# A change to a kernel

A Trainium2 kernel in Tile. Each change is traced through the code before it is run; then its result is given, and at the end why.

## The inputs

From the reference program:

~~~python
D_MODEL = 1024
BATCH = 1
SEQ = 256
DEPTH = 1
HEAD_DIM = 64
HEADS_DIFF = 4
HEADS_MOBA = 8
N_HEADS_TOTAL = HEADS_DIFF + HEADS_MOBA
DIFF_WIDTH = HEADS_DIFF * 2 * HEAD_DIM
MOBA_WIDTH = HEADS_MOBA * HEAD_DIM
MIX_WIDTH = DIFF_WIDTH + MOBA_WIDTH
IN_PROJ_WIDTH = 3 * MIX_WIDTH
DIFF_Q_BLOCK = 128
MOBA_BLOCK = 256
MOBA_TOPK = 3
MOBA_Q_CHUNK = 16
NUM_BUCKETS = 32
MAX_DISTANCE = 2048
N_GROUPS = 4
EXPERTS_PER_GROUP = 8
N_EXPERTS = N_GROUPS * EXPERTS_PER_GROUP
EXPERTS_PER_TOKEN = 2
EXPERT_HIDDEN = 256
DISPATCH_CHUNK = 256
RMS_EPS = 1e-6
NEG_INF = -1e30
DEPTH_2 = 2
N_MIXERS = 2
NORM_EPS = 1e-6
D_RNN = 128 * round(4 * D_MODEL / (3 * 128))
LRU_BLOCKS = 16
LRU_BLOCK = D_RNN // LRU_BLOCKS
LRU_C = 8.0
CONV_WIDTH = 4
FOX_HEADS = 16
FOX_HEAD_DIM = D_MODEL // FOX_HEADS
QUERY_BLOCK = 128
PEER_HEADS = 8
PEER_KEYS = 128
PEER_EXPERTS = PEER_KEYS * PEER_KEYS
PEER_TOPK = 16
PEER_QDIM = 256
PEER_HALF = PEER_QDIM // 2
TOKEN_CHUNK = 128
def setup_inputs(seed=0):
    out = dict(first_inputs(seed))
    for name, value in second_inputs(seed + 1).items():
        if name != "x":
            out[name + "_2"] = value
    return out
def setup_inputs(seed=0):
    import zlib
    import numpy as np
    out = dict(_drawn_inputs(seed))
    spreads = {}
    factors = {'lambda_q1': 8.0,
     'moba_q_g': 3.332,
     'moba_k_g': 3.183,
     'l0_mix_norm_g_2': 2.948,
     'l0_lru_conv_b_2': 3.394,
     'l0_lru_ra_b_2': 8.0,
     'l0_lru_ri_b_2': 8.0,
     'l0_ffn_norm_g_2': 4.503,
     'l0_ffn_mod_b_2': 5.556,
     'l1_mix_norm_g_2': 8.0,
     'l1_mix_mod_b_2': 8.0,
     'l1_fox_f_b_2': 2.713,
     'l1_fox_q_norm_g_2': 8.0,
     'l1_fox_k_norm_g_2': 8.0,
     'l1_ffn_norm_g_2': 4.882,
     'l1_ffn_mod_b_2': 6.735}
    for name, (base, spread) in spreads.items():
        noise = np.random.default_rng([zlib.crc32(name.encode()), seed]).standard_normal(out[name].shape)
        drawn = base * np.exp(spread * noise) if base else spread * noise
        out[name] = __import__('jax').numpy.asarray(drawn.astype(out[name].dtype))
    for name, factor in factors.items():
        out[name] = (out[name] * factor).astype(out[name].dtype)
    return out
~~~

## The kernel

This version passes the check below. Parts that the changes do not touch are left out, as marked.

~~~python
import math
from contextlib import ExitStack
import concourse.bass as bass
import concourse.tile as tile
from concourse import mybir
F32 = mybir.dt.float32
F32R = mybir.dt.float32r
BF16 = mybir.dt.bfloat16
I32 = mybir.dt.int32
U32 = mybir.dt.uint32
AF = mybir.ActivationFunctionType
ALU = mybir.AluOpType
AX = mybir.AxisListType
PSUM = bass.MemoryType.PSUM
DRAM = bass.MemoryType.DRAM
P = 128
T = 256
D = 1024
EPS = 1e-6
NEG = -1e30
def view(x, offset, ap):
    return bass.AP(tensor=x.tensor, offset=x.offset + offset, ap=ap)
# ... lines 23 to 29 left out
class Kern:
    def __init__(self, ctx, tc, io):
        self.ctx, self.tc, self.nc, self.io = ctx, tc, tc.nc, io
        nc = self.nc
        self.cp = ctx.enter_context(tc.tile_pool(name="cp", bufs=1))
        self.sp = ctx.enter_context(tc.tile_pool(name="sp", bufs=2))
        self.pt = ctx.enter_context(tc.tile_pool(name="pt", bufs=2, space=PSUM))
# ... lines 37 to 41 left out
    def consts(self):
# ... lines 43 to 46 left out
        self.ident = cp.tile([P, P], F32, name="ident")
        nc.vector.tensor_scalar(self.ident, jp, 0.0, None, op0=ALU.is_equal)
# ... lines 49 to 57 left out
    def pool(self, ctx, name, bufs=1, **kw):
        return ctx.enter_context(self.tc.tile_pool(name=name, bufs=bufs, reuse_waits="tile", **kw))
    def stream(self, ctx, slots):
        self.wp = self.pool(ctx, "wp", slots)
        self.hp = self.pool(ctx, "hp")
    def raw(self, n=2048):
        return self.wp.tile([P, 2048], F32, tag="w", name="w")[:, :n]
    def load(self, src, n=2048):
        v = self.raw(n)[:src.shape[0]]
        if len(src.shape) == 3:
            v = v[:, :src.shape[1] * src.shape[2]].rearrange("p (a b) -> p a b", a=src.shape[1])
        self.nc.sync.dma_start(v, src)
        return v
# ... lines 71 to 79 left out
        for _ in self.rsqrt_steps(*a):
# ... lines 81 to 104 left out
    def norm_T(self, scale, bias=None, parts=True, h=None, ws=None):
# ... lines 106 to 122 left out
        if parts:
            hi = self.hp.tile([P, 8, T], F32R, tag="hi", name="hi")
            lo = self.hp.tile([P, 8, T], F32R, tag="lo", name="lo")
# ... lines 126 to 128 left out
            ps = self.pt.tile([P, 2, 2, P], F32, tag="tr", name="n_tr")
# ... lines 130 to 150 left out
    def col(self, src, name, n=8):
# ... lines 152 to 154 left out
class Stream:
    def __init__(self, K, srcs, ahead=3, raw=3, count=None):
        self.K, self.srcs, self.ahead, self.done, self.out = K, srcs, ahead, 0, {}
        self.raw, self.loaded, self.count = raw, [], count or 2 * len(srcs)
    def load(self, upto):
        while len(self.loaded) < min(upto, len(self.srcs)):
            src = self.srcs[len(self.loaded)]
            self.loaded.append(src(self.K) if callable(src) else self.K.load(src, 2048))
# ... lines 163 to 171 left out
    def prep(self, upto):
        while self.done < min(upto, self.count):
            j = self.done
            self.load(j // 2 + self.raw)
# ... lines 176 to 179 left out
    def first(self, n):
        self.lows = []
        for j in range(n):
            x = self.half(j)
            self.out[j] = self.parts(x)
            self.K.nc.scalar.activation(self.out[j][0], x, AF.Copy)
            self.lows.append(x)
            self.done += 1
    def low(self):
        if self.lows:
            j = self.done - len(self.lows)
            hi, lo = self.out[j]
            self.K.nc.vector.tensor_sub(lo, self.lows.pop(0), hi.bitcast(F32))
# ... lines 193 to 195 left out
def attend(K, aw, S, units):
    nc = K.nc
    def unit(halves, t, diff, finish):
        nk = P * (t + 1)
        Pr = aw.tile([P, 2, 256], F32, tag="Pr", name="Pr", bufs=3)
        sm = aw.tile([P, 2], F32, tag="sme", name="sme", bufs=3)
# ... lines 202 to 204 left out
        def biased(r):
            Sb[r] = aw.tile([P, 256], F32, tag="Sb", name="Sb", bufs=2)
            mx[r] = aw.tile([P, 1], F32, tag="mx", name="mx", bufs=4)
            nc.vector.tensor_tensor_reduce(out=Sb[r][:, :nk], in0=S[r][:, :nk], in1=halves[r][2], scale=-1.0, scalar=-NEG,
                                           op0=ALU.add, op1=ALU.min, accum_out=mx[r])
# ... lines 210 to 223 left out
        if diff is not None:
# ... lines 225 to 227 left out
            nc.vector.scalar_tensor_tensor(Pr[:, 0, :nk], Pr[:, 0, :nk], rc[:, 0:1], Pr[:, 1, :nk], op0=ALU.mult, op1=ALU.add)
        else:
            nc.scalar.activation(Pr[:, 0, :nk], Pr[:, 0, :nk], AF.Copy, scale=rc[:, 0:1])
# ... lines 231 to 233 left out
        tr = K.pt.tile([P, 2, 2, P], F32, tag="tr", name="ptr")
        for r in range(nr):
            for j in range(t + 1):
                nc.tensor.transpose(tr[:, r, j, :], Pr[:, r, j * P:(j + 1) * P], K.ident)
        yield
        PT = aw.tile([P, 2, 2, P], F32, tag="PT", name="PT", bufs=2)
        nc.scalar.activation(PT[:, :nr, :t + 1], tr[:, :nr, :t + 1], AF.Copy)
        yield
        yield from finish(PT)
    todo, live = list(units), []
# ... lines 244 to 252 left out
def steps(g, n=1):
    for _ in range(n):
# ... lines 255 to 262 left out
def finish_rows(go, done, pr, s0, s1):
# ... lines 264 to 271 left out
    for _ in pr:
        pass
def residual(K, acc, gate):
    nc = K.nc
    for t in range(2):
        for h in range(2):
            xs = K.x[t][:, h * 512:(h + 1) * 512]
            if gate is None:
                nc.vector.tensor_add(xs, acc[t][h], xs)
            else:
                g = K.raw(512)
                nc.vector.tensor_mul(g, acc[t][h], gate[:, h * 512:(h + 1) * 512])
                (nc.gpsimd if t else nc.vector).tensor_tensor(out=xs, in0=g, in1=xs, op=ALU.add)
def block1_attention(K):
    nc, io, sp, cp, tc = K.nc, K.io, K.sp, K.cp, K.tc
    with ExitStack() as ctx:
        ap_ = K.pool(ctx, "at")
        aw = K.pool(ctx, "aw", 2)
        w_in, w_out, W = io["w_in"], io["w_out"], 3072
        order = ((0, "qd", 0), (1, "kd", 1), (2, "vd", None), (3, "qm", 2), (4, "km", 3), (5, "vm", None))
        ws = Stream(K, [view(w_in, c * 512 + 4 * k4 * W, [[8 * W, P], [W, 4], [1, 512]]) for c, _, _ in order for k4 in range(2)])
        g1 = K.col(io["norm1_g"], "g1")
        ws.load(2)
# ... lines 295 to 297 left out
        for i, n in enumerate(("diff_q_g", "diff_k_g", "moba_q_g", "moba_k_g")):
            for r in range(2):
                nc.gpsimd.dma_start(gq[64 * r:64 * r + 64, i:i + 1], view(io[n], 0, [[1, 64], [1, 1]]))
        gsub = ap_.tile([P, 1], F32, name="gsub")
        nc.gpsimd.dma_start(gsub, view(io["diff_sub_g"], 0, [[1, P], [1, 1]]))
        tmp = K.raw(1024)
        lr = tmp[:1, 640:896].rearrange("p (a b) -> p a b", a=4)
        for i, n in enumerate(("lambda_q1", "lambda_q2", "lambda_k1", "lambda_k2")):
# ... lines 306 to 315 left out
        _, hi, lo, _ = K.norm_T(g1, ws=ws)
# ... lines 317 to 319 left out
        def tables():
            nc.vector.tensor_scalar(anti, ja, 0.0, None, op0=ALU.is_equal)
            ptb = K.pt.tile([P, 512], F32, tag="tr", name="ptb")
# ... lines 323 to 333 left out
            pg = K.pt.tile([P, 512], F32, tag="tr", name="pg")
# ... lines 335 to 347 left out
            nc.vector.tensor_scalar(lam1, lam1, -(0.8 - 0.6), None, op0=ALU.add)
            yield
            plam = K.pt.tile([P, 512], F32, tag="tr", name="plam")
            nc.tensor.matmul(plam[:, 0:1], K.ones[0:1, :], lam1, start=True, stop=True)
            nc.vector.tensor_copy(nlam, plam[:, 0:1])
            tb0 = [K.raw(1536).rearrange("p (a b) -> p a b", a=6) for _ in range(2)]
            for i in range(2):
                nc.sync.dma_start(tb0[i], view(gd, 6 * i * 383, [[1, P], [383, 6], [1, 256]]))
            yield
            yield
            for j in range(6):
                pf = K.pt.tile([P, 512], F32, tag="tr", name="pf")
                nc.tensor.matmul(pf, anti, tb0[j // 3][:, 2 * (j % 3):2 * (j % 3) + 2, :], start=True, stop=True)
                nc.scalar.activation(tb.rearrange("p a b -> p (a b)")[:, 512 * j:512 * j + 512], pf, AF.Copy)
# ... lines 362 to 365 left out
        def post(ps, name, gi, pool):
            if gi is None:
                nc.scalar.activation(vv[name][0], ps[0], AF.Copy)
# ... lines 369 to 383 left out
            for t in range(2):
                qn = aw.tile([P, 8, 64], F32, tag=f"qn{t}", name="qn", bufs=1)
# ... lines 386 to 389 left out
            for t in range(2):
                tr = pool.tile([P, 4, P], F32, tag="acc", name="qtr")
                for i in range(4):
                    nc.tensor.transpose(tr[:, i, :], res[t][:, 2 * i:2 * i + 2, :], K.ident)
                o = qk[name][:, :, t * P:(t + 1) * P]
                if t == 0:
                    nc.scalar.activation(o, tr, AF.Copy, scale=gq[:, gi:gi + 1])
                    yield
                else:
                    nc.vector.tensor_scalar(o, tr, gq[:, gi:gi + 1], None, op0=ALU.mult)
        def chunk(i, pool, hook):
            ps = [pool.tile([P, 512], F32, tag="acc", name="acc") for _ in range(2)]
            for j in range(4):
                w = ws.get(4 * i + j)
                for t in range(2):
                    for k in range(2):
                        kk = 2 * j + k
                        K.mm3(ps[t], (hi[:, kk, t * P:(t + 1) * P], lo[:, kk, t * P:(t + 1) * P]),
# ... lines 408 to 411 left out
        with ExitStack() as c1:
# ... lines 413 to 418 left out
            for i in range(3):
                nxt = chunk(i, acc, early)
                for g in (pend,):
                    for _ in g:
# ... lines 423 to 425 left out
        for g in (pend, tabs):
            for _ in g:
# ... lines 428 to 432 left out
        def diff_done(c, t):
            def f(PT):
                o = K.pt.tile([P, P], F32, tag="tr", name="do")
# ... lines 436 to 440 left out
                nc.scalar.activation(yd[t][:, c, :], o, AF.Copy)
# ... lines 442 to 455 left out
                tr = K.pt.tile([P, 4, P], F32, tag="tr", name="dtr")
                for i in range(4):
                    nc.tensor.transpose(tr[:, i, :], yn[:, i, :], K.ident)
                yield
                q = slice(t * P, (t + 1) * P)
                nc.scalar.activation(mhi[:, 0:4, q], tr, AF.Copy, scale=gsub)
                nc.vector.scalar_tensor_tensor(mlo[:, :, q], tr, gsub, mhi[:, 0:4, q].bitcast(F32), op0=ALU.mult, op1=ALU.subtract)
            return f
        def moba_done(c, t):
            def f(PT):
                o = K.pt.tile([P, P], F32, tag="tr", name="mo")
# ... lines 467 to 489 left out
        with ExitStack() as c2:
# ... lines 491 to 497 left out
            for i in range(3, 6):
                nxt = chunk(i, accB, late)
                for _ in pend:
# ... lines 501 to 503 left out
            for _ in pend:
                pass
            wo = Stream(K, [view(w_out, 2 * j * P * D, [[D, P], [P * D, 2], [1, D]]) for j in range(4)], ahead=2)
            wo.load(2)
# ... lines 508 to 511 left out
        finish_rows(go, done, project(K, acc, wo, mixT, 8), 28, 34)
        residual(K, acc, None)
CAP = 32
def block1_moe(K):
    nc, io, sp, tc = K.nc, K.io, K.sp, K.tc
    with ExitStack() as ctx:
        mp = ctx.enter_context(tc.tile_pool(name="mp", bufs=1, reuse_waits="tile"))
        mw = ctx.enter_context(tc.tile_pool(name="mw", bufs=2, reuse_waits="tile"))
        pm = ctx.enter_context(tc.tile_pool(name="pm", bufs=2, space=PSUM, reuse_waits="tile"))
        g2 = K.col(io["norm2_g"], "g2")
        rg = mp.tile([P, 8, 4], F32, name="rg")
        nc.scalar.dma_start(rg, view(io["router_group"], 0, [[32, P], [4, 8], [1, 4]]))
        re = mp.tile([P, 4, 8, 8], F32, name="re")
        nc.scalar.dma_start(re, view(io["router_expert"], 0, [[64, P], [8 * D, 4], [8, 8], [1, 8]]))
        iot = mp.tile([P, 256], F32, name="iot")
        nc.gpsimd.iota(iot, pattern=[[1, 256]], base=0, channel_multiplier=0, allow_small_or_imprecise_dtypes=True)
        slotp = mp.tile([P, 8], F32, name="slotp")
        nc.gpsimd.iota(slotp, pattern=[[P, 8]], base=0, channel_multiplier=1, allow_small_or_imprecise_dtypes=True)
        md = mod_steps(K, ctx, "l0_mix", [pm.tile([P, 512], F32, tag="gu", name="md") for i in range(2)], 8)
        steps(md, 3)
        h = mp.tile([P, 8, T], F32, name="h")
        _, _, _, xp = K.norm_T(g2, parts=False, h=h)
        steps(md, 2)
        rw = mp.tile([P, 8, 36], F32, name="rw")
        nc.vector.tensor_copy(rw[:, :, 0:4], rg)
        nc.vector.tensor_copy(rw[:, :, 4:].rearrange("p k (g e) -> p k g e", g=4), re.rearrange("p g k e -> p k g e"))
        xs_ = K.hp.tile([P, 2, 8, P], F32, tag="hi", name="xs")
        L = mp.tile([P, 2, 36], F32, name="L")
        Lg = mp.tile([P, 2, 8], F32, name="Lg")
# ... lines 541 to 543 left out
        pl = pm.tile([P, 512], F32, tag="sm", name="pl", bufs=1)
# ... lines 545 to 547 left out
        nc.scalar.activation(LT, pl[:36, :T], AF.Copy)
        pl = K.pt.tile([P, 2, 36], F32, tag="tr", name="plT")
        for t in range(2):
            nc.tensor.transpose(pl[:, t, :], LT[:, t * P:(t + 1) * P], K.ident[:36, :36])
# ... lines 552 to 554 left out
        gm = mp.tile([P, 2, 8], F32, name="gm")
        gi = mp.tile([P, 2, 8], U32, name="gi")
# ... lines 557 to 559 left out
        ex = mp.tile([P, 2, 4], F32, name="ex")
        nc.vector.tensor_sub(ex, L[:, :, 0:4], gm[:, :, 0:1].to_broadcast([P, 2, 4]))
        nc.scalar.activation(ex, ex, AF.Exp)
        pg = mp.tile([P, 2], F32, name="pg")
        nc.vector.reduce_sum(pg, ex, axis=AX.X)
        nc.vector.reciprocal(pg, pg)
        gf = mp.tile([P, 2], F32, name="gf")
        nc.vector.tensor_copy(gf, gi[:, :, 0])
        pen = mp.tile([P, 2, 4], F32, name="pen")
        nc.vector.tensor_tensor(out=pen, in0=iot[:, None, 0:4].to_broadcast([P, 2, 4]), in1=gf[:, :, None].to_broadcast([P, 2, 4]),
                                op=ALU.not_equal)
        nc.vector.tensor_scalar(pen, pen, NEG, None, op0=ALU.mult)
        ME = mp.tile([P, 2, 32], F32, name="ME")
        nc.vector.tensor_tensor(out=ME.rearrange("p t (g e) -> p t g e", g=4), in0=L[:, :, 4:].rearrange("p t (g e) -> p t g e", g=4),
                                in1=pen[:, :, :, None].to_broadcast([P, 2, 4, 8]), op=ALU.add)
        ev = mp.tile([P, 2, 8], F32, name="ev")
        ei = mp.tile([P, 2, 8], U32, name="ei")
        for t in range(2):
            nc.vector.max(out=ev[:, t, :], in_=ME[:, t, :])
            nc.vector.max_index(out=ei[:, t, :], in_max=ev[:, t, :], in_values=ME[:, t, :])
        ef = mp.tile([P, 2, 2], F32, name="ef")
        nc.vector.tensor_copy(ef, ei[:, :, 0:2])
        wt = mp.tile([P, 2, 2], F32, name="wt")
        e1 = mp.tile([P, 2], F32, name="e1")
        nc.vector.tensor_sub(e1, ev[:, :, 1], ev[:, :, 0])
        nc.scalar.activation(e1, e1, AF.Exp)
        den = mp.tile([P, 2], F32, name="den")
        nc.vector.tensor_scalar(den, e1, 1.0, None, op0=ALU.add)
        nc.vector.reciprocal(den, den)
        nc.vector.tensor_mul(wt[:, :, 0], den, pg)
        nc.vector.tensor_mul(wt[:, :, 1], wt[:, :, 0], e1)
        oh = mp.tile([P, 2, 2, 32], F32, name="oh")
        for t in range(2):
            for c in range(2):
                nc.vector.tensor_scalar(oh[:, t, c, :], iot[:, 0:32], ef[:, t, c:c + 1], None, op0=ALU.is_equal)
        M = mp.tile([P, 2, 32], F32, name="M")
        nc.vector.tensor_add(M, oh[:, :, 0, :], oh[:, :, 1, :])
        pp = pm.tile([P, 2, 32], F32, tag="sm", name="pp", bufs=1)
        nc.tensor.matmul(pp[:, 0, :], K.strict, M[:, 0, :], start=True, stop=True)
        nc.tensor.matmul(pp[:, 1, :], K.strict, M[:, 1, :], start=True, stop=False)
        nc.tensor.matmul(pp[:, 1, :], K.ones, M[:, 0, :], start=False, stop=True)
        pq = mp.tile([P, 2, 2, 32], F32, name="pq")
        nc.vector.tensor_tensor(out=pq, in0=oh, in1=pp[:, :, None, :].to_broadcast([P, 2, 2, 32]), op=ALU.mult)
        pos = mp.tile([P, 2, 2], F32, name="pos")
        nc.vector.reduce_sum(pos, pq, axis=AX.X)
        over = mp.tile([P, 2, 2], F32, name="over")
        nc.vector.tensor_scalar(over, pos, float(CAP), None, op0=ALU.is_ge)
        slot = mp.tile([P, 2, 2], F32, name="slot")
        nc.vector.scalar_tensor_tensor(slot, ef, float(CAP), pos, op0=ALU.mult, op1=ALU.add)
        nc.vector.scalar_tensor_tensor(slot, over, 1e6, slot, op0=ALU.mult, op1=ALU.add)
        po = pm.tile([P, 512], F32, tag="sm", name="po", bufs=1)
        nc.tensor.matmul(po[:1, :4], K.ones[:, 0:1], over, start=True, stop=True)
        nover = mp.tile([1, 1], F32, name="nover")
        nc.vector.reduce_sum(nover, po[:1, :4], axis=AX.X)
# ... lines 614 to 657 stand in the diff
        def build_oh(g):
            o = mp.tile([P, 2, 256], F32, name=f"OH{g}", tag="OH", bufs=2)
            for t in range(2):
                f = mw.tile([P, 256], F32, tag="ohf", name="ohf")
                nc.vector.tensor_scalar(f, iot, sg[:, g, t, 0:1], None, op0=ALU.is_equal)
                nc.vector.scalar_tensor_tensor(o[:, t, :], iot, sg[:, g, t, 1:2], f, op0=ALU.is_equal, op1=ALU.add)
            return o
        XG = {}
        def gather_part(g, o, k):
            if k == 0:
                XG[g] = mp.tile([P, 2, 8, P], F32, name=f"XG{g}", tag="XG", bufs=3)
            ps = pm.tile([P, 2, 256], F32, tag="y", name="gx")
            for kk in range(2):
                for t in range(2):
                    nc.tensor.matmul(ps[:, kk, :], xs_[:, t, k + kk, :], o[:, t, :], start=t == 0, stop=t == 1)
            for kk in range(2):
                dst, src, gain = XG[g][:, :, k + kk, :], ps[:, kk, :].rearrange("p (a b) -> p a b", a=2), g2[:, k + kk:k + kk + 1]
                if k % 4:
                    nc.scalar.activation(dst, src, AF.Copy, scale=gain)
                else:
                    nc.vector.tensor_scalar(dst, src, gain, None, op0=ALU.mult)
        o0 = build_oh(0)
        for k in range(0, 8, 2):
            gather_part(0, o0, k)
        SW = mp.tile([P, 2, 2, T], F32, name="SW")
        for i, src in enumerate((slot, wt)):
            ps = K.pt.tile([P, 2, 2, P], F32, tag="tr", name="swp")
            for c in range(2):
                for t in range(2):
                    nc.tensor.transpose(ps[:, c, t, :], src[:, t, c:c + 1].to_broadcast([P, P]), K.ident)
            nc.scalar.activation(SW[:, i].rearrange("p c (a b) -> p c a b", a=2), ps, AF.Copy)
        YS, CW = {}, {}
# ... lines 690 to 695 stand in the diff
            x = XG[i // 2][:, i % 2]
            gu = pm.tile([P, 512], F32, tag="gu", name="gu")
            for j, n in enumerate(("w_gate", "w_up")):
                for k in range(8):
                    for r in range(4):
                        s = r * CAP
                        nc.tensor.matmul(gu[s:s + CAP, j * 256:j * 256 + 256], x[:, k, s:s + CAP], W[n, r][:, k, :],
                                         start=k == 0, stop=k == 7, tile_position=(0, s))
            sl = mw.tile([P, 256], F32, tag="sl", name="sl")
            nc.scalar.activation(sl, gu[:, 0:256], AF.Silu)
            hid = mw.tile([P, 2, P], F32, tag="hid", name="hid")
            nc.vector.tensor_mul(hid, sl.rearrange("s (p k) -> s k p", k=2), gu[:, 256:].rearrange("s (p k) -> s k p", k=2))
            f = mw.tile([P, 2, T], F32, tag="cwf", name="cwf")
            CW[i] = mw.tile([P, T], F32, tag="cw", name="cw", bufs=4)
            nc.vector.scalar_tensor_tensor(f, SW[:, 0], slotp[:, i:i + 1], SW[:, 1], op0=ALU.is_equal, op1=ALU.mult)
            nc.vector.tensor_add(CW[i], f[:, 0, :], f[:, 1, :])
            return W, hid
        def expert_out(i, W, hid):
            ps = K.pt.tile([P, 2, P], F32, tag="tr", name="htr")
            for k in range(2):
                nc.tensor.transpose(ps[:, k, :], hid[:, k, :], K.ident)
            hT = mw.tile([P, 2, P], F32, tag="hidT", name="hidT")
            nc.scalar.activation(hT, ps, AF.Copy)
            YS[i] = XG[i // 2][:, i % 2].rearrange("p a b -> p (a b)")
            for h_ in range(2):
                y = pm.tile([P, 512], F32, tag="y", name="y")
                for k in range(2):
                    for r in range(4):
                        s = r * CAP
                        nc.tensor.matmul(y[s:s + CAP, :], hT[:, k, s:s + CAP], W["w_down", r][:, k, h_ * 512:h_ * 512 + 512],
                                         start=k == 0, stop=k == 1, tile_position=(0, s))
                if h_:
                    nc.scalar.activation(YS[i][:, 512:], y, AF.Copy)
                else:
                    nc.vector.tensor_copy(YS[i][:, :512], y)
        def combine(i):
            for t in range(2):
                for h_ in range(2):
                    ps = pm.tile([P, 512], F32, tag="sm" if h_ else "cb", name="cb", bufs=1)
# ... lines 735 to 740 stand in the diff
            if g < 3 and j == 0:
                o = build_oh(g + 1)
            cur = expert_in(i)
            if g < 3:
                for k in range(4 * j, 4 * j + 4, 2):
                    gather_part(g + 1, o, k)
            if i > 1:
                combine(i - 2)
            if prev:
                expert_out(i - 1, *prev)
            prev = cur
        combine(6)
        expert_out(7, *prev)
        combine(7)
def mod_setup(K):
    nc, io = K.nc, K.io
    K.c = K.col(io["c_2"], "c")
    nc.scalar.activation(K.c, K.c, AF.Silu)
def mod_steps(K, ctx, name, banks, ahead=2):
    nc, io = K.nc, K.io
    w, b = io[name + "_mod_w_2"], io[name + "_mod_b_2"]
    acc = K.pool(ctx, "md_" + name).tile([P, 768], F32, name="macc")
    cols = K.md[name] = K.cp.tile([P, 4, 8], F32, name="mc_" + name)
    d = K.md_rows[name] = K.dp.tile([3, D], F32, name="md_" + name)
    nc.gpsimd.dma_start(cols[:, 3, :], view(io[name + "_norm_g_2"], 0, [[8, P], [1, 8]]))
    for j in range(4):
        for o, at, n in ((0, 512 * j, 512), (512, 2 * D + 256 * j, 256)):
            nc.gpsimd.dma_start(acc[32 * j:32 * j + 32, o:o + n], view(b, at, [[0, 32], [1, n]]))
    srcs = [view(w, k * 3 * D, [[24 * D, P], [1, 2 * D]]) for k in range(8)]
    srcs += [view(w, k * 3 * D + 2 * D, [[24 * D, P], [3 * D, 2], [1, D]]) for k in range(0, 8, 2)]
    def run():
        pieces = []
        for i in range(len(srcs)):
            while len(pieces) < min(i + 1 + ahead, len(srcs)):
                pieces.append(K.load(srcs[len(pieces)]))
            v = pieces[i]
            for k in (i,) if i < 8 else (2 * i - 16, 2 * i - 15):
                n, x = (512, v) if i < 8 else (256, v[:, k % 2, :])
                for j in range(4):
                    nc.tensor.matmul(banks[i // 8][32 * j:32 * j + 32, :n], K.c[:, k:k + 1].to_broadcast([P, 32]), x[:, n * j:n * j + n],
                                     start=k == 0, stop=k == 7, tile_position=(0, 32 * j))
            if i % 8 == 7 or i == len(srcs) - 1:
                o, n, to = (0, 512, 0) if i < 8 else (512, 256, 2 * D)
                nc.vector.tensor_add(acc[:, o:o + n], banks[i // 8][:, :n], acc[:, o:o + n])
                nc.gpsimd.dma_start(view(d, to, [[n, 4], [1, n]]), acc[0:P:32, o:o + n])
            if i == 9:
                nc.gpsimd.dma_start(cols[:, 0:2, :], view(d, 0, [[8, P], [D, 2], [1, 8]]))
                nc.gpsimd.tensor_tensor(out=cols[:, 2, :], in0=cols[:, 1, :], in1=cols[:, 3, :], op=ALU.mult)
                nc.gpsimd.tensor_tensor(out=cols[:, 2, :], in0=cols[:, 2, :], in1=cols[:, 3, :], op=ALU.add)
# ... lines 790 to 794 left out
def gate_rows(K, name, gate):
    K.nc.sync.dma_start(gate, view(K.md_rows[name], 2 * D, [[0, P], [1, D]]))
    return gate
RN, LB, NB = 1408, 88, 16
AH, SL = 3, 9
ORDER = tuple((k, "xxxxgggggg"[:i].count(k)) for i, k in enumerate("xxxxgggggg"))
EARLY = 5
LK = 96
def lru(K):
    nc, io, sp, tc = K.nc, K.io, K.sp, K.tc
    with ExitStack() as ctx:
# ... lines 806 to 808 left out
        W = 2 * RN
        CH = 4 * LB
        pieces = {"x": lambda n: [view(io["l0_lru_in_w_2"], n * CH + 4 * k4 * W, [[8 * W, P], [W, 4], [1, CH]]) for k4 in range(2)],
                  "g": lambda n: [view(io["l0_lru_in_w_2"], RN + 256 * n, [[8 * W, P], [W, 8], [1, min(256, RN - 256 * n)]])]}
# ... lines 813 to 817 left out
        ws.load(2)
        sA, sB = mod_cols(K, "l0_mix")
        prm = lp.tile([P, LB], F32, name="prm")
        nc.gpsimd.dma_start(prm[0:64, :], view(io["l0_lru_conv_w_2"], 0, [[LB, 64], [1, LB]]))
        for i, n in enumerate(("conv_b", "ra_b", "ri_b", "lambda")):
            nc.gpsimd.dma_start(prm[64 + 16 * i:80 + 16 * i, :], view(io[f"l0_lru_{n}_2"], 0, [[LB, 16], [1, LB]]))
        gw = lp.tile([LK, 2, NB, LB], F32, name="gw")
        xcs = [lp.tile([LK, 4, T], F32, name=f"xc{i}") for i in range(2)]
        _, hi, lo, _ = K.norm_T(sA, sB, ws=ws)
# ... lines 827 to 829 left out
        for i, n in enumerate(("ra_w", "ri_w")):
            nc.gpsimd.dma_start(gw[:LB, i], view(io[f"l0_lru_{n}_2"], 0, [[LB, LB], [LB * LB, NB], [1, LB]]))
# ... lines 832 to 834 left out
        def params():
            pp = K.pt.tile([P, P], F32, tag="tr", name="prt")
            nc.tensor.transpose(pp[:LB, :], prm, K.ident)
# ... lines 838 to 846 left out
            nc.vector.scalar_tensor_tensor(la, e[:, 1], -4.0, e[:, 0], op0=ALU.mult, op1=ALU.add)
# ... lines 848 to 853 left out
        def chunk(i, pool, hooks):
            ps = [pool.tile([P, CH], F32, tag="acc", name="lacc", bufs=4) for _ in range(2)]
            for j in range(4):
                w = ws.get(first["x", i] + j)
                for k in range(2):
                    for t in range(2):
                        kk = 2 * j + k
                        K.mm3(ps[t], (hi[:, kk, t * P:(t + 1) * P], lo[:, kk, t * P:(t + 1) * P]),
# ... lines 862 to 864 left out
            nc.scalar.activation(rows[:, 0], ps[0], AF.Copy)
            nc.vector.tensor_copy(rows[:, 1], ps[1])
            return rows
        def chunk_T(i, pool, hooks):
            n = min(2, RN // P - 2 * i)
            ps = pool.tile([P, 2, T], F32, tag="acc", name="gacc", bufs=2 if acc else 4)
            for m in range(n):
                w = ws.get(first["g", i] + m)
                for k in range(8):
                    K.mm3(ps[:, m, :], [z[:, k, :] for z in w], (hi[:, k, :], lo[:, k, :]), k == 0, k == 7)
# ... lines 875 to 878 left out
        def turn(rows, half):
            tr = K.pt.tile([LB, 2, 2, P], F32, tag="tr", name="ltr")
            for b in range(2):
                for t in range(2):
                    nc.tensor.transpose(tr[:, b, t, :], rows[:, t, (2 * half + b) * LB:(2 * half + b + 1) * LB], K.ident)
            return tr.rearrange("p b t q -> p b (t q)")
        def post_x(rows, c):
# ... lines 886 to 888 left out
            for half in range(4):
                if half >= 2:
                    for s in range(1, 4):
                        for b in range(2):
                            m = 2 * (half - 2) + b
                            wi = (3 - s) * 16 + 4 * c + m
                            nc.vector.scalar_tensor_tensor(xc[:LB, m, s:], trs[half - 2][:, b, :T - s], pc[:, wi:wi + 1], xc[:LB, m, s:], op0=ALU.mult, op1=ALU.add)
# ... lines 896 to 906 left out
            for half in range(3):
                for b in (2 * half - 2, 2 * half - 1):
                    if b >= 0:
                        n = 4 * c + b
                        for i, dst in enumerate((rt, it)):
                            nc.scalar.activation(dst[:, b, :], gs[b][:, i, :], AF.Tanh, bias=hb[:, i, n:n + 1], scale=0.5)
                for b in (2 * half, 2 * half + 1):
                    if b < 4:
                        g = lg[0].tile([LB, 2, T], F32, tag="tr", name="lg")
# ... lines 916 to 919 left out
            nc.vector.scalar_tensor_tensor(rt, rt, 1.0, la[:, q, None].to_broadcast([LB, 4, T]), op0=ALU.add, op1=ALU.mult)
            nc.vector.scalar_tensor_tensor(it, it, 1.0, xc[:LB], op0=ALU.add, op1=ALU.mult)
# ... lines 922 to 926 left out
            a2 = lw.tile([LB, 4, T], F32, tag="a2", name="a2", bufs=1)
            nc.vector.tensor_mul(a2, rt, rt)
            nc.vector.scalar_tensor_tensor(th, a2, 1.0, th, op0=ALU.add, op1=ALU.mult)
# ... lines 930 to 936 left out
            nc.vector.tensor_tensor_scan(f(hc), f(rt), f(th), 0.0, op0=ALU.mult, op1=ALU.add)
# ... lines 938 to 944 left out
            for _ in range(1):
                yield
            rows_in[0] += 4 * LB
        def post_g(ps, i):
            n = ps.shape[1]
            y = lw.tile([P, 2, T], F32, tag="gel", name="gel", bufs=3)[:, :n]
# ... lines 951 to 956 left out
            h, l = (lw.tile([P, 2, T], F32R, tag="y" + r, name="y" + r, bufs=3)[:, :n] for r in ("hi", "lo"))
            nc.scalar.activation(h, y, AF.Copy)
# ... lines 959 to 963 left out
        def out(n=1):
            while acc and n and outs[0] in ready:
                k = outs[0]
                h, l = ready.pop(k)
                w = wo.get(k)
# ... lines 969 to 975 left out
        def last_rows(K):
            v = K.raw().rearrange("p (a b) -> p a b", a=2)
            nc.sync.dma_start(v[:, 0, :], view(w, 10 * P * D, [[D, P], [1, D]]))
            return v
        wo = Stream(K, [view(w, 2 * j * P * D, [[D, P], [P * D, 2], [1, D]]) for j in range(5)] + [last_rows], ahead=2, raw=2,
                    count=RN // P)
        hooks = [params()]
        with ExitStack() as c1:
            pl = K.pool(c1, "pl", space=PSUM)
            lg.append(K.pt)
            hooks.append(mod_steps(K, ctx, "l0_ffn", [pl.tile([P, 512], F32, name=f"md{i}") for i in range(2)]))
            for i, (kind, n) in enumerate(ORDER[:EARLY]):
# ... lines 988 to 1003 left out
def log1p(K, out, e, s, t):
    nc = K.nc
    nc.vector.tensor_scalar(t, e, 2.0, None, op0=ALU.add)
# ... lines 1007 to 1009 left out
    nc.vector.tensor_scalar(out, t, 2.0 / 15, 2.0 / 13, op0=ALU.mult, op1=ALU.add)
    for n in (11, 9, 7, 5, 3, 1):
        nc.vector.tensor_mul(out, out, t)
        nc.vector.tensor_scalar(out, out, 2.0 / n, None, op0=ALU.add)
    nc.vector.tensor_mul(out, out, s)
def fox(K):
    nc, io, sp, tc = K.nc, K.io, K.sp, K.tc
    W = 4 * D + 16
    H, E = 16, 64
    with ExitStack() as ctx:
# ... lines 1020 to 1024 left out
        ws = Stream(K, [view(w_in, c * 512 + 4 * k4 * W + (16 if c > 5 else 0), [[8 * W, P], [W, 4], [1, 512]])
                        for c in order for k4 in range(2)])
        ws.load(2)
        sA, sB = mod_cols(K, "l1_mix")
        wf = fp.tile([P, 8, 16], F32, name="wf")
        nc.gpsimd.dma_start(wf, view(w_in, 3 * D, [[8 * W, P], [W, 8], [1, 16]]))
        fb = fp.tile([16, 1], F32, name="fb")
        nc.gpsimd.dma_start(fb, view(io["l1_fox_f_b_2"], 0, [[1, 16], [1, 1]]))
        gn = fp.tile([66, 2], F32, name="gn")
        nc.gpsimd.memset(gn, 1.0)
        for i, n in enumerate(("q", "k")):
            nc.gpsimd.dma_start(gn[0:64, i:i + 1], view(io[f"l1_fox_{n}_norm_g_2"], 0, [[1, 64], [1, 1]]))
        mask = fp.tile([P, 256], F32, name="mask")
        mi = aw.tile([P, 256], I32, tag="Sb", name="mi", bufs=2)
        nc.gpsimd.iota(mi, pattern=[[1, 256]], base=-128, channel_multiplier=-1)
        _, hi, lo, _ = K.norm_T(sA, sB, ws=ws)
        cum = fp.tile([P, 2, 2, 16], F32, name="cum")
        def forget():
# ... lines 1043 to 1048 left out
            ps = K.pt.tile([P, 512], F32, tag="tr", name="fps")
            for k in range(8):
                K.mm3(ps[:16, :T], (whi[:, k, :], wlo[:, k, :]), (hi[:, k, :], lo[:, k, :]), k == 0, k == 7)
# ... lines 1052 to 1054 left out
            pz = K.pt.tile([P, 512], F32, tag="tr", name="pz")
            for t in range(2):
                nc.tensor.transpose(pz[:, 16 * t:16 * t + 16], zT[:, t * P:(t + 1) * P], K.ident[:16, :16])
# ... lines 1058 to 1068 left out
            pc = K.pt.tile([P, 512], F32, tag="tr", name="pc")
# ... lines 1070 to 1080 left out
        def chunk(i, pool, hook):
            ps = [pool.tile([P, 512], F32, tag="acc", name="facc") for _ in range(2)]
            for j in range(4):
                w = ws.get(4 * i + j)
                for k in range(2):
                    for t in range(2):
                        kk = 2 * j + k
                        K.mm3(ps[t], (hi[:, kk, t * P:(t + 1) * P], lo[:, kk, t * P:(t + 1) * P]),
# ... lines 1089 to 1091 left out
        def chunk_T(i, pool, hook):
            ps = [pool.tile([P, 2, T], F32, tag="acc", name="foacc") for _ in range(2)]
            wt = []
            for j in range(4):
                wt.append(ws.get(4 * i + j))
            for m in range(4):
                for k in range(8):
                    w = wt[k // 2]
                    c = slice(m * P, (m + 1) * P)
                    K.mm3(ps[m // 2][:, m % 2, :], (w[0][:, k % 2, c], w[1][:, k % 2, c]), (hi[:, k, :], lo[:, k, :]), k == 0, k == 7)
                hook(m)
            return ps
        def post_qk(ps, half, qi, pool):
# ... lines 1105 to 1117 left out
            for t in range(2):
                qn = aw.tile([P, 8, 66], F32, tag=f"qn{t}", name="fqn", bufs=1)
# ... lines 1120 to 1125 left out
            for t in range(2):
                for g in range(2):
                    tr = pool.tile([66, 4, P], F32, tag="acc", name="fqtr")
                    for i in range(4):
                        nc.tensor.transpose(tr[:, i, :], res[t][:, 4 * g + i, :], K.ident)
                    o = qT[qi][:, 8 * half + 4 * g:8 * half + 4 * g + 4, t * P:(t + 1) * P]
                    if g == 0:
                        nc.scalar.activation(o, tr, AF.Copy, scale=gn[:, qi:qi + 1])
                    else:
                        nc.vector.tensor_scalar(o, tr, gn[:, qi:qi + 1], None, op0=ALU.mult)
                if t == 0:
                    yield
        def post_v(ps, half):
            nc.scalar.activation(v[0][:, half * 512:half * 512 + 512], ps[0], AF.Copy)
# ... lines 1140 to 1145 left out
        def segment(half, pool, hook):
            pend = iter(())
            for i in range(4):
# ... lines 1149 to 1152 left out
                for _ in pend:
# ... lines 1154 to 1157 left out
            for _ in pend:
                pass
        def finish(c, t):
            def f(PT):
                o = K.pt.tile([P, P], F32, tag="tr", name="fmo")
# ... lines 1163 to 1168 left out
                y = aw.tile([P, P], F32, tag="fy", name="fy", bufs=2)
                nc.vector.scalar_tensor_tensor(y, sig[:, c, q], 1.0, o, op0=ALU.add, op1=ALU.mult)
                yield
                yh, yl = oT(c, q)
                nc.scalar.activation(yh, y, AF.Copy, scale=0.5)
# ... lines 1174 to 1201 left out
        wo = Stream(K, [view(w, 2 * j * P * D, [[D, P], [P * D, 2], [1, D]]) for j in range(4)], ahead=2)
# ... lines 1203 to 1213 left out
def peer(K, L):
    nc, io, sp, tc = K.nc, K.io, K.sp, K.tc
    pre = f"l{L}_peer_"
    with ExitStack() as ctx:
# ... lines 1218 to 1222 left out
        R = ExitStack()
        rp = K.pool(R, "rp")
        fw = K.pool(R, "pw", 2)
# ... lines 1226 to 1261 left out
            ps = K.pt.tile([P, 4, P], F32, tag="tr", name="n_tr")
# ... lines 1263 to 1291 left out
            ps = K.pt.tile([P, 2, T], F32, tag="tr", name="pq")
# ... lines 1293 to 1312 left out
        ps = K.pt.tile([P, 2, T], F32, tag="tr", name="pq")
# ... lines 1314 to 1474 left out
            ps = K.pt.tile([P, 3, P], F32, tag="tr", name="eTp")
# ... lines 1476 to 1576 left out
        wt = K.pool(ctx, "wt")
# ... lines 1578 to 1601 left out
            ps = K.pt.tile([P, 4, P], F32, tag="tr", name="wps")
# ... lines 1603 to 1613 left out
        flow, turn_ = [], [0]
# ... lines 1615 to 1645 left out
        def load(e):
            if e < P:
                rows_[e] = gp.tile([P, D], F32, tag="g", name="vr")
                nc.sync.dma_start(rows_[e], view(io[pre + "v_2"], e * P * D, [[D, P], [1, D]]))
        his, ws = {}, {}
        def vparts(e):
            if e < P and e not in his:
                his[e] = vp.tile([P, D], F32R, tag="vh", name="vh", bufs=3)
                lo = gp.tile([P, D], F32R, tag="g", name="vl")
# ... lines 1655 to 1699 left out
        for _ in range(5):
# ... lines 1701 to 1724 left out
    io = {}
    for name, a in zip(_INS, args):
        io[name] = a[0] if len(a.shape) > 1 and a.shape[0] == 1 and name != "c_2" else a
    out = args[len(_INS)][0]
    K = Kern(ctx, tc, io)
# ... lines 1730 to 1766 left out
    for i, (shape, dtype) in enumerate(_OUTS):
# ... lines 1768 to 1773 left out
~~~

## The check

Each version is built for the chip and then run in the instruction-level simulator with its race detector on. The run must end, and the outputs must be finite and agree with the reference within bounds. A version can fail by a data race, a semaphore race, a deadlock, NaN or inf, wrong values, a read of memory that it has not written, or a refusal by the build. The simulator fills memory that was never written with NaN and refuses most reads of bytes that still belong to an earlier tile. Tile gives a tile its slot at its first write; tiles of one tag take their slots in the order in which the code first writes them, while other ready work may be reordered; a deadlock over slots is found when the kernel is built.

## Change 1, to the kernel above

~~~diff
--- before.py
+++ after.py
@@ -614,44 +614,6 @@
         nov = mp.tile([1, 1], I32, name="nov")
         nc.vector.tensor_copy(nov, nover)
         steps(md, 4)
-        def load(src):
-            w = mp.tile([P, 2, 8, P], F32, name="fw", tag="XG", bufs=3).rearrange("p a b c -> p (a b c)")
-            w = w.rearrange("p (a b) -> p a b", a=src.shape[1])
-            nc.sync.dma_start(w, src)
-            return w
-        n = nc.values_load(nov, min_val=0, max_val=512)
-        with tc.If(n > 0):
-            wo = mp.tile([P, 2, 2], F32, name="wo")
-            nc.vector.tensor_mul(wo, wt, over)
-            WO = mp.tile([P, 2, 32], F32, name="WO")
-            for t in range(2):
-                nc.vector.tensor_scalar(WO[:, t], oh[:, t, 0, :], wo[:, t, 0:1], None, op0=ALU.mult)
-                nc.vector.scalar_tensor_tensor(WO[:, t], oh[:, t, 1, :], wo[:, t, 1:2], WO[:, t], op0=ALU.mult, op1=ALU.add)
-            for e in range(32):
-                W = [load(view(io[m], e * D * 256, [[2048, P], [256, 8], [1, 256]])) for m in ("w_gate", "w_up")]
-                wd = load(view(io["w_down"], e * D * 256, [[2048, P], [D, 2], [1, D]]))
-                for t in range(2):
-                    gu = pm.tile([P, 512], F32, tag="gu", name="fgu")
-                    for j in range(2):
-                        for k in range(8):
-                            nc.tensor.matmul(gu[:, j * 256:j * 256 + 256], h[:, k, t * P:(t + 1) * P], W[j][:, k, :],
-                                             start=k == 0, stop=k == 7)
-                    sl = mw.tile([P, 256], F32, tag="sl", name="fsl")
-                    nc.scalar.activation(sl, gu[:, 0:256], AF.Silu)
-                    nc.vector.tensor_scalar(sl, sl, WO[:, t, e:e + 1], None, op0=ALU.mult)
-                    hid = mw.tile([P, 2, P], F32, tag="hid", name="fhid")
-                    nc.vector.tensor_mul(hid, sl.rearrange("s (p k) -> s k p", k=2), gu[:, 256:].rearrange("s (p k) -> s k p", k=2))
-                    ps = K.pt.tile([P, 2, P], F32, tag="tr", name="fhtr")
-                    for k in range(2):
-                        nc.tensor.transpose(ps[:, k, :], hid[:, k, :], K.ident)
-                    hT = mw.tile([P, 2, P], F32, tag="hidT", name="fhidT")
-                    nc.scalar.activation(hT, ps, AF.Copy)
-                    for q in range(2):
-                        y = pm.tile([P, 512], F32, tag="y", name="fy")
-                        for k in range(2):
-                            nc.tensor.matmul(y, hT[:, k, :], wd[:, k, q * 512:q * 512 + 512], start=k == 0, stop=k == 1)
-                        xs = K.x[t][:, q * 512:q * 512 + 512]
-                        nc.vector.tensor_add(xs, y, xs)
         sg = mp.tile([P, 4, 2, 2], F32, name="sg")
         for g in range(4):
             nc.vector.tensor_scalar(sg[:, g], slot, -256.0 * g, None, op0=ALU.add)
@@ -690,6 +652,8 @@
         def expert_in(i):
             W = {}
             for n in ("w_gate", "w_up", "w_down"):
+                if i == 2 and n == "w_down":
+                    general()
                 for r in range(4):
                     e = (4 * i + r) * D * 256
                     W[n, r] = K.load(view(io[n], e, [[2048, P], [D, 2], [1, D]] if n == "w_down" else [[2048, P], [256, 8], [1, 256]]), 2048)
@@ -735,6 +699,46 @@
                     nc.tensor.matmul(ps, CW[i][:, t * P:(t + 1) * P], YS[i][:, h_ * 512:h_ * 512 + 512], start=True, stop=True)
                     xs = K.x[t][:, h_ * 512:h_ * 512 + 512]
                     nc.vector.tensor_add(xs, ps, xs)
+        def load(src):
+            w = K.hp.tile([P, 2048], F32, name="fw", tag="lo").rearrange("p (a b) -> p a b", a=src.shape[1])
+            nc.sync.dma_start(w, src)
+            return w
+        def general():
+            n = nc.values_load(nov, min_val=0, max_val=512)
+            with tc.If(n > 0):
+                wo = mp.tile([P, 2, 2], F32, name="wo")
+                nc.vector.tensor_mul(wo, wt, over)
+                WO = mp.tile([P, 2, 32], F32, name="WO")
+                for t in range(2):
+                    nc.vector.tensor_scalar(WO[:, t], oh[:, t, 0, :], wo[:, t, 0:1], None, op0=ALU.mult)
+                    nc.vector.scalar_tensor_tensor(WO[:, t], oh[:, t, 1, :], wo[:, t, 1:2], WO[:, t], op0=ALU.mult, op1=ALU.add)
+                for e in range(32):
+                    gus = [pm.tile([P, 512], F32, tag="gu", name="fgu") for _ in range(2)]
+                    for j, m in enumerate(("w_gate", "w_up")):
+                        w = load(view(io[m], e * D * 256, [[2048, P], [256, 8], [1, 256]]))
+                        for t in range(2):
+                            for k in range(8):
+                                nc.tensor.matmul(gus[t][:, j * 256:j * 256 + 256], h[:, k, t * P:(t + 1) * P], w[:, k, :],
+                                                 start=k == 0, stop=k == 7)
+                    wd = load(view(io["w_down"], e * D * 256, [[2048, P], [D, 2], [1, D]]))
+                    for t in range(2):
+                        gu = gus[t]
+                        sl = mw.tile([P, 256], F32, tag="sl", name="fsl")
+                        nc.scalar.activation(sl, gu[:, 0:256], AF.Silu)
+                        nc.vector.tensor_scalar(sl, sl, WO[:, t, e:e + 1], None, op0=ALU.mult)
+                        hid = mw.tile([P, 256], F32, tag="ohf", name="fhid").rearrange("p (a b) -> p a b", a=2)
+                        nc.vector.tensor_mul(hid, sl.rearrange("s (p k) -> s k p", k=2), gu[:, 256:].rearrange("s (p k) -> s k p", k=2))
+                        ps = K.pt.tile([P, 2, P], F32, tag="tr", name="fhtr")
+                        for k in range(2):
+                            nc.tensor.transpose(ps[:, k, :], hid[:, k, :], K.ident)
+                        hT = mw.tile([P, 2, P], F32, tag="hidT", name="fhidT")
+                        nc.scalar.activation(hT, ps, AF.Copy)
+                        for q in range(2):
+                            y = pm.tile([P, 512], F32, tag="y", name="fy")
+                            for k in range(2):
+                                nc.tensor.matmul(y, hT[:, k, :], wd[:, k, q * 512:q * 512 + 512], start=k == 0, stop=k == 1)
+                            xs = K.x[t][:, q * 512:q * 512 + 512]
+                            nc.vector.tensor_add(xs, y, xs)
         prev, o = None, None
         for i in range(8):
             g, j = divmod(i, 2)
~~~

### Trace

1. Hunks in order.
 - Hunk 1 removes `load` (tag "XG", bufs=3), the `values_load` of `nov`, and the `tc.If` block that ran before `sg`.
 - Hunk 2 makes `expert_in` call `general()` at i == 2, after eight `K.load` tiles (w_gate, w_up) and before the four w_down tiles.
 - Hunk 3 adds a new `load` on `K.hp` tag "lo", and `general` with two "gu" banks per expert. `fhid` moves from tag "hid" to "ohf", and the three weight tiles of an expert share one buffer.

2. Names. `general` and the new `load` are defined after `expert_in` but before `for i in range(8)`. The first call comes in the third trip, so both names are bound. `n` inside `general` is its own local, so the loop variable `n` of `expert_in` keeps "w_down". `W` is not assigned in `general`, and `WO` and `wo` are local. `tc`, `h`, `oh`, `wt`, `over` and `nov` come from the enclosing function. All but `tc` are `mp` tiles with own tags at bufs=1, written earlier, and no printed line writes them again. This closes on `nc.vector.tensor_copy(nov, nover)` and the tile lines before it.

3. Shapes. `K.hp.tile([P, 2048], F32)` is 8192 bytes per partition, and `lo` as [P, 8, 256] F32R is also 8192. The view for w_gate is a=8, b=256, against source [128, 8, 256]. For w_down it is a=2, b=1024. `w[:, k, :]` is 256 wide and `wd[:, k, q*512:...]` is 512. `fhid` is 256 floats viewed as (2, 128), the same size as `f` in tag "ohf". The operands are F32 SBUF into PSUM, as fp32 matmuls take them.

4. Is the "lo" buffer held by someone? `K.norm_T(g2, parts=False, h=h)` skips the `if parts:` allocation, and `xs_` takes tag "hi", not "lo". An earlier `lo` is read by the attention chunks, all traced before. Within `general`, gate e is written, read by 16 matmuls, then up e takes the slot, then 16 matmuls, then wd e, read by the last matmuls for t=0 and 1. Gate e+1 then waits on those. Each new first write depends only on readers already traced, so bufs=1 forms no cycle. Whether `K.hp` is the attention's pool, and so whether "lo" adds 8 KiB, stands in lines left out; the total cannot be formed.

5. PSUM groups. `gus[0]` and `gus[1]` are two banks, and "gu" has bufs=2. For e=0 the order is j=0: t=0 k=0..7 into columns 0..255, then t=1 in the other bank. j=1 follows: t=0 with start=True. The Trainium skill on PSUM says the first matmul of a group clears the written bits of the whole bank in its quadrants, not the data. Does that break the gate sum? That group ended at `stop=k == 7` before j=1 began, so its data stays and nothing more is added. The j=1 group starts with overwrite and adds for k=1..7. Both halves are right.

6. Can the two "gu" tiles be taken at the call? Earlier holders are the `md` banks, `gu` of expert 0 and `gu` of expert 1. The last is read by the Silu and by the `hid` multiply inside `expert_in(1)`. For e=1 the tiles wait for the e=0 readers, inside the same body. The `md` banks were already followed by expert tiles of the same tag in the old order. At i=2 the `gu` of `expert_in` comes after `general`, and its slot is freed by the readers of e=31.

7. Live tiles at the call: `prev` holds (W, hid) of expert 1, whose `expert_out` comes after. Tag "hid" has two slots, hid(0) and hid(1); `general` would collide with hid(1) in that tag, but it uses "ohf". The last holders of "ohf" are `f` of `build_oh(2)`, called just before `expert_in(2)` and fully read there. "sl": read within `expert_in(1)`. "hidT": read by `expert_out(0)` at i=1. "tr": read by the activation into `hT`. "y": the last tiles are those of `expert_out(0)`, evacuated to `YS[0]`. No tag used by `general` has an outstanding reader after it.

8. Does any tile of `general` displace XG? XG[0] (also YS[0]) and XG[1] are live; XG[2] is first written after `expert_in(2)`. The new `load` no longer uses "XG", so three slots serve XG[0..2]. `o` of `build_oh(2)` stays in "OH" across the block, where nothing touches that tag.

9. Weight slots around the If. Stream tiles of an expert number 12. Before the If, tiles 24..31 are loaded while w_down of expert 1 (20..23) is still needed by `expert_out(1)` behind the If. So the If sits between, and if tile 31 needed a slot of 20..23, the load before the block would wait for matmuls after it. Tiles 20..31 are twelve tiles live together; a clash needs S below 12. Gate/up of expert 1 and w_down of expert 0 are all read before the If, so with S of 12 or more nothing waits forward. The call stands just before tile 32, where a 13th live tile would begin. The slot count passed to `stream` is in lines left out. `mod_steps(..., 8)` keeps nine pieces, which shows only S of nine or so.

10. Values. Does the later position change what `general` computes or adds? It reads `h`, not K.x, and adds into K.x. `combine(0)` is first traced at i=2 after `expert_in(2)`, so these are plain sums in the same tiles, each a read-modify-write of xs on VectorE whose order Tile tracks. `xs_` was made before both and is a separate buffer. Overflowed choices get slot plus 1e6, so `combine` leaves them out, and `wo = wt*over` supplies them once. The call happens once, at i == 2, even though `r` loops inside: the `if` precedes `for r`. No double add.

11. Engines. `hid` has one PSUM input and one SBUF input on VectorE. The add into xs also has one PSUM input. No GpSimd op touches PSUM. DMA inside the block goes from DRAM to SBUF on sync. `nov` has range 0 to 512, and the count of flags is at most 512.

12. Weighing. Names, shapes, PSUM flags, tag lifetimes and the sum into K.x all close. The riskiest new access is the use of live-adjacent tags inside the If while expert 1 is half done; `tag="ohf"` for `fhid` and `tag="lo"` for the weights close it. What remains open is the unseen slot count and space; if it fails, a slot deadlock or lack of space would be the form. The forecast is a pass.

Verdict before the run: it passes the check (chance of passing: 77 in 100).

### Result

The version passed the check. It also gave the right result on a Trainium2 chip.

## Why change 1 passed

A near version deadlocked:

~~~text
DeadlockException: Deadlock detected!
Tile fhid_2270 (needed by I-2219, BassTileConditionalBlock from kernel.py::708) is waiting for a slot of tag 'hid' of pool 'mw' (bufs=2); only 1 of that tag's slots is held (by hid_2137), but this control-flow block can't start until as many are free as its body uses.
If the tiles on a line above must be live at the same time, raise bufs= for their tag or give some of them another tag.
  line 1774, in kernel: with _tile.TileContext(nc) as tc, ExitStack() as ctx:
~~~

From that version to this one:

~~~diff
--- before.py
+++ after.py
@@ -727,5 +727,5 @@
                         nc.scalar.activation(sl, gu[:, 0:256], AF.Silu)
                         nc.vector.tensor_scalar(sl, sl, WO[:, t, e:e + 1], None, op0=ALU.mult)
-                        hid = mw.tile([P, 2, P], F32, tag="hid", name="fhid")
+                        hid = mw.tile([P, 256], F32, tag="ohf", name="fhid").rearrange("p (a b) -> p a b", a=2)
                         nc.vector.tensor_mul(hid, sl.rearrange("s (p k) -> s k p", k=2), gu[:, 256:].rearrange("s (p k) -> s k p", k=2))
                         ps = K.pt.tile([P, 2, P], F32, tag="tr", name="fhtr")
~~~

The `tc.If` block now stands inside `expert_in(2)`, while `prev` still holds expert 1's `(W, hid)`, whose reader `expert_out(i - 1, *prev)` is written after the block. By the message, a control-flow block starts only when as many slots of a tag are free as its body uses. The body writes `fhid` many times, so it needs both slots of its tag. In the near version that tag was "hid": `hid_2137`, likely expert 1's, held one of the two slots, and its release lay behind the block, so neither could go first.

Here `fhid` is `mw.tile([P, 256], F32, tag="ohf", name="fhid")`. The last tiles of "ohf" before the block are the two `f` tiles of `build_oh(2)`, which reads each `f` in its own `scalar_tensor_tensor` before `expert_in(2)`. Both slots can therefore come free. The tags "gu", "sl", "hidT", "y", "tr", and "lo" of `K.hp` likewise have their printed readers before the block. `load` has left "XG", whose slots hold XG[0] and XG[1]. The rule comes from the message; the lifetimes come from the code.

The trace in hindsight. The forecast was right. Step 7 decided it: hid(1) outlives the block, and "ohf" does not.

Step 7 is right about the last holders of "ohf": trip i=2 has g=1, so `build_oh(g + 1)` is `build_oh(2)`. Step 9 is right about nine pieces: `min(i + 1 + ahead, len(srcs))` gives nine at i=0. 

Step 9's slot count, and step 4's space, rested on left-out lines; the pass settles both for the build. Step 7 did not state the message's rule that a block needs its tag's slots free at its start.

To carry over. When a `tc.If` block is moved between a tile's write and its later reader, check each tag of which the body first writes tiles: as many slots as those tiles use must be free before the block starts, and a tile whose reader stays behind the block keeps its slot.
